# A change to a kernel

A Trainium2 kernel in Tile. Each change is traced through the code before it is run; then its result is given, and at the end why.

## The inputs

From the reference program:

~~~python
D_MODEL = 1024
BATCH = 1
SEQ = 128
DEPTH = 1
DEC_BATCH = 1
DEC_SEQ = 512
PAST_LEN = 128
GRID_W = 64
N_HEADS = 16
N_KV_HEADS = 4
HEAD_DIM = 64
ATT_WIDTH = N_HEADS * HEAD_DIM
KV_WIDTH = N_KV_HEADS * HEAD_DIM
CONV_WIDTH = D_MODEL
CONV_K = 3
D_FF = 2816
Q_BLOCK = 128
ROPE_THETA = 10000.0
AXIS_DIM = HEAD_DIM // 2
N_ADA = 6
EPS = 1e-6
IN_SPLITS = (ATT_WIDTH, KV_WIDTH, KV_WIDTH, CONV_WIDTH, CONV_WIDTH, CONV_WIDTH, D_MODEL, D_MODEL)
IN_WIDTH = 3 * CONV_WIDTH + ATT_WIDTH + 2 * KV_WIDTH + 2 * D_MODEL
kernel_name = "hybrid_diffusion_prefix_gqa_shortconv_step"
_drawn_inputs = setup_inputs
def setup_inputs(seed: int = 0) -> dict:
    key = jax.random.key(seed)
    ks = jax.random.split(key, 24)
    f32 = jnp.float32
    nrm = lambda k, shape, s: (jax.random.normal(k, shape, f32) * s)
    gain = lambda k, shape: 1.0 + 0.05 * jax.random.normal(k, shape, f32)
    return {
        "x_prompt": nrm(ks[0], (BATCH, SEQ, D_MODEL), 1.0),
        "x_sample": nrm(ks[1], (DEC_BATCH, DEC_SEQ, D_MODEL), 1.0),
        "cache_k": nrm(ks[2], (DEC_BATCH, DEPTH, PAST_LEN, N_KV_HEADS, HEAD_DIM), 1.0),
        "cache_v": nrm(ks[3], (DEC_BATCH, DEPTH, PAST_LEN, N_KV_HEADS, HEAD_DIM), 1.0),
        "c": nrm(ks[4], (DEC_BATCH, D_MODEL), 1.0),
        "c_ctx": nrm(ks[5], (D_MODEL,), 1.0),
        "w_ada": nrm(ks[6], (DEPTH, D_MODEL, N_ADA * D_MODEL), 0.5 * D_MODEL ** -0.5),
        "b_ada": nrm(ks[7], (DEPTH, N_ADA * D_MODEL), 0.01),
        "g_pre1": gain(ks[8], (DEPTH, D_MODEL)),
        "g_post1": gain(ks[9], (DEPTH, D_MODEL)),
        "g_pre2": gain(ks[10], (DEPTH, D_MODEL)),
        "g_post2": gain(ks[11], (DEPTH, D_MODEL)),
        "w_in": nrm(ks[12], (DEPTH, D_MODEL, IN_WIDTH), D_MODEL ** -0.5),
        "q_norm": gain(ks[13], (DEPTH, HEAD_DIM)),
        "k_norm": gain(ks[14], (DEPTH, HEAD_DIM)),
        "w_att_out": nrm(ks[15], (DEPTH, ATT_WIDTH, D_MODEL), ATT_WIDTH ** -0.5),
        "conv_w": nrm(ks[16], (DEPTH, CONV_K, CONV_WIDTH), CONV_K ** -0.5),
        "w_conv_out": nrm(ks[17], (DEPTH, CONV_WIDTH, D_MODEL), CONV_WIDTH ** -0.5),
        "w_o": nrm(ks[18], (DEPTH, D_MODEL, D_MODEL), D_MODEL ** -0.5),
        "w_up": nrm(ks[19], (DEPTH, D_MODEL, 2 * D_FF), D_MODEL ** -0.5),
        "conv_ffn": nrm(ks[20], (DEPTH, CONV_K, 2 * D_FF), CONV_K ** -0.5),
        "w_down": nrm(ks[21], (DEPTH, D_FF, D_MODEL), D_FF ** -0.5),
    }
def setup_inputs(seed=0):
    import zlib
    import numpy as np
    out = dict(_drawn_inputs(seed))
    spreads = {}
    factors = {'cache_k': 8.0,
     'cache_v': 8.0,
     'b_ada': 3.529,
     'g_post1': 3.463,
     'g_pre2': 2.903,
     'g_post2': 3.943,
     'q_norm': 8.0}
    for name, (base, spread) in spreads.items():
        noise = np.random.default_rng([zlib.crc32(name.encode()), seed]).standard_normal(out[name].shape)
        drawn = base * np.exp(spread * noise) if base else spread * noise
        out[name] = __import__('jax').numpy.asarray(drawn.astype(out[name].dtype))
    for name, factor in factors.items():
        out[name] = (out[name] * factor).astype(out[name].dtype)
    return out
~~~

## The kernel

This version passes the check below. Parts that the changes do not touch are left out, as marked.

~~~python
import math
from contextlib import ExitStack
import numpy as np
import concourse.bass as bass
import concourse.tile as tile
from concourse import mybir
from concourse.masks import make_identity
from concourse._compat import with_exitstack
F32 = mybir.dt.float32
F32R = mybir.dt.float32r
AF = mybir.ActivationFunctionType
ALU = mybir.AluOpType
AX = mybir.AxisListType
D = 1024
KT = 8
NCTX = 128
NTOK = 640
NT = 5
HD = 64
NH = 16
NKV = 4
# ... lines 22 to 24 left out
HALF = NCOL // 2
NACT = NCOL - 2
NRING = 4
# ... lines 28 to 31 left out
OFF = 192
BLKS = ((0, 320), (320, 640))
ZB = 4
# ... lines 35 to 53 left out
def trunk_layer(ctx, tc, x_prompt, x_sample, cache_k, cache_v, c, c_ctx, w_ada, b_ada, g_pre1, g_post1, g_pre2,
# ... lines 55 to 57 left out
    V, S, G, PE = nc.vector, nc.scalar, nc.gpsimd, nc.tensor
# ... lines 59 to 68 left out
    wp = ctx.enter_context(tc.tile_pool(name="wp", bufs=3))
    ra = ctx.enter_context(tc.tile_pool(name="ra", bufs=1))
    dp = ctx.enter_context(tc.tile_pool(name="dp", bufs=1, space=bass.MemoryType.DRAM))
    early = ExitStack()
    ps = early.enter_context(tc.tile_pool(name="ps", bufs=3, space=bass.MemoryType.PSUM))
    single = ExitStack()
    psa = single.enter_context(tc.tile_pool(name="psa", bufs=1, side="right", space=bass.MemoryType.PSUM))
# ... lines 76 to 81 left out
    def ps2():
        return ps.tile([128, 1024], F32, tag="s2", name=nm("s2"), bufs=3)
    S1 = [psa.tile([128, 512], F32, name=f"s1{x}") for x in "ab"]
    s1_next = [0]
    def ps1():
        s1_next[0] ^= 1
        return S1[1 - s1_next[0]]
# ... lines 89 to 92 left out
    state = {"next": 0, "raw": [], "cut": [], "limit": 10}
    def raw_tile():
        return wp.tile([128, 1024], F32, tag="raw", name=nm("raw"), bufs=3)
    class Unit:
        def __init__(self, parts, n):
            self.parts, self.n = parts, n
        def at(self, k, c0=0, cols=None):
            a = k * self.n + c0
            return tuple(x[:, a:a + (self.n if cols is None else cols)] for x in self.parts)
    def split(raw, eng):
        n = raw.shape[1]
        hi = wp.tile([128, 1024], F32R, tag="whi", name=nm("whi"), bufs=3)
        lo = wp.tile([128, 1024], F32R, tag="wlo", name=nm("wlo"), bufs=3)
        S.activation(hi[:, :n], raw, AF.Copy)
        eng.tensor_tensor(out=lo[:, :n], in0=raw, in1=hi[:, :n].bitcast(F32), op=ALU.subtract)
        return hi, lo
    def fetch(i):
        while len(state["raw"]) < min(i, len(units), state["limit"]):
            w, k0, nk, c0, n = units[len(state["raw"])]
# ... lines 112 to 115 left out
    def cut_upto(m, eng=V):
        while len(state["cut"]) < min(m, len(units), state["limit"]):
            w, k0, nk, c0, n = units[len(state["cut"])]
            raw = state["raw"][len(state["cut"])]
            state["cut"].append(Unit(split(raw[:, :nk * n], eng), n))
    def next_unit(eng=V):
# ... lines 122 to 126 left out
    def mm3(out, ah, al, bh, bl, start, stop):
        PE.matmul(out, ah, bh, start=start, stop=False)
        PE.matmul(out, ah, bl, start=False, stop=False)
        PE.matmul(out, al, bh, start=False, stop=stop)
    def gemm_block(out, unit, xh, xl, blk):
        b0, b1 = BLKS[blk]
# ... lines 133 to 137 left out
        for blk in range(2):
# ... lines 139 to 157 left out
    UH = region(ra, "r0", [KT, NTOK], F32R, "UH")
    UL = region(ra, "r1", [KT, NTOK], F32R, "UL")
# ... lines 160 to 162 left out
        G.tensor_scalar(out=var, in0=ssq, scalar1=inv, scalar2=EPS, op0=ALU.mult, op1=ALU.add)
        G.tensor_tensor(out=r, in0=var, in1=mhalf[:, :n], op=ALU.pow)
# ... lines 165 to 167 left out
    def ada_mm(out, raw, row=0, start=True, stop=True):
# ... lines 169 to 187 left out
    def ada2_fold(acc):
# ... lines 189 to 191 left out
        for which in range(4):
            src = p[:, 16 * which:16 * which + 16].rearrange("p (f r) -> p r f", r=2)
# ... lines 194 to 206 left out
    gp = gates.enter_context(tc.tile_pool(name="gp", bufs=1, side="right"))
    gate0 = gp.tile([128, NTOK], F32, name="gate0")
    atts = ExitStack()
    kvp_ = atts.enter_context(tc.tile_pool(name="kv", bufs=1))
    fixed = ctx.enter_context(ExitStack())
    fixed.enter_context(tc.manual_schedule(engines={mybir.EngineType.PE, mybir.EngineType.Activation, mybir.EngineType.DVE}))
    with tc.tile_pool(name="pro", bufs=2) as pro, tc.manual_schedule(engines={mybir.EngineType.SP}):
# ... lines 214 to 216 left out
        for _ in range(WARM):
            PE.transpose(wps[:, 0:128], ident, ident)
        def load_rows(srcs, eng):
            rows = pro.tile([72, 128], F32, tag="rows", name=nm("rows"), bufs=2)
# ... lines 221 to 257 left out
        xns, rs, xps, pas, es = {}, {}, {}, {}, {}
# ... lines 259 to 270 left out
        def x_copy(t, hf):
            src = xps[t].rearrange("p (k c) -> p k c", c=128)[:, 4 * hf:4 * hf + 4]
            dst = xT[:, 4 * hf:4 * hf + 4, t * 128:(t + 1) * 128]
# ... lines 274 to 277 left out
        def ada1_mm(g, i):
# ... lines 279 to 282 left out
            for k in range(KT):
                j, raw, m = 32 * (k % 4), araws[g][i * n + k * n // KT], k % (KT // n) * 128 * n
                PE.matmul(out[j:j + 32, :], s32[:, 32 * k + 30:32 * k + 62], raw[:, m:m + 128 * n], start=k < 4, stop=k >= 4,
                          tile_position=(0, j))
# ... lines 287 to 310 left out
        KH = kvp_.tile([128, NKV, NTOK], F32R, name="KH")
        KL = kvp_.tile([128, NKV, NTOK], F32R, name="KL")
# ... lines 313 to 317 left out
        def k_done(t, p):
            p = p.rearrange("p (h c) -> p h c", c=128)
            c0 = 0 if t in (0, 5) else t * 128
# ... lines 321 to 355 left out
        kv01, kv23, kv4a = ps2(), ps2(), ps2()
# ... lines 357 to 365 left out
        for f in range(KT):
            g = {0: 2, 2: 3, 4: 4, 5: 5}.get(f - 1)
# ... lines 368 to 373 left out
            if f == 2:
                nc.sync.dma_start(vd[0:NCTX, :], cache_v.rearrange("t h d -> t (h d)"))
                rows2 = load_rows((g_post1, g_pre2, g_post2, conv_w), nc.sync)
                ck = ckrt[:, 0:512].rearrange("p (h i d) -> p h i d", h=NKV, i=2)
# ... lines 378 to 381 left out
                both = [kvp_.tile([128, 9, HD], F32, name=x) for x in ("tabq", "tabk")]
                gains = [x[:, 8:9, :] for x in both]
                tabs = [x[:, 0:8, :].rearrange("p (t s) d -> p t s d", s=2) for x in both]
                for gain, src in zip(gains, (q_norm, k_norm)):
                    nc.sync.dma_start(gain[:, 0, :], src.broadcast_to((128, HD)))
                ada_loads(4, [XT[:, i, :] for i in (0, 1)])
            fetch(min(f + 5, 10))
            if f == 0:
                ada_loads(3, [XT[:, 4, :]] + [araw_tile() for _ in range(3)])
            kv_mm(f, (0, 1))
            if f + 1 < KT:
                g = {0: 1, 1: 2, 3: 3, 5: 4, 6: 5}.get(f)
# ... lines 394 to 399 left out
            if f == KT - 3:
                V.tensor_scalar(out=gains[0], in0=gains[0], scalar1=HD ** -0.5, scalar2=None, op0=ALU.mult)
                for i in range(2):
                    for a in range(2):
                        V.tensor_tensor(out=tabs[i][:, :, 0, a * 32:a * 32 + 32], in0=rt[:, :, 0, a * 32:a * 32 + 32],
                                        in1=gains[i][:, :, a * 32:a * 32 + 32].broadcast_to((128, 4, 32)), op=ALU.mult)
                        for hf in range(2):
                            d0, s0 = a * 32 + hf * 16, a * 32 + (1 - hf) * 16
                            V.tensor_tensor(out=tabs[i][:, :, 1, d0:d0 + 16], in0=rt[:, :, 1, d0:d0 + 16],
                                            in1=gains[i][:, :, s0:s0 + 16].broadcast_to((128, 4, 16)), op=ALU.mult)
            if f == KT - 2:
                cut_upto(9)
                p = ps1()
                k_turn(5, ck, p)
                k_done(5, p)
                ptr = ps1()
                PE.transpose(ptr[:, 0:48], rows2, ident[0:48, 0:48])
                V.tensor_copy(feat[:, 72:120], ptr[:, 0:48])
                V.tensor_scalar(out=feat[:, F_POST1:F_POST2 + KT], in0=feat[:, F_POST1:F_POST2 + KT], scalar1=D ** 0.5, scalar2=None,
                                op0=ALU.mult)
        state["next"] = KT
    AH = region(ra, "r2", [KT, NTOK], F32R, "AH")
    AL = region(ra, "r3", [KT, NTOK], F32R, "AL")
    with tc.tile_pool(name="att", bufs=2) as at:
        PT = at.tile([128, 6, 2, NTOK], F32, name="PT", bufs=1)
        CT = at.tile([128, 4, 128], F32, name="CT", bufs=1)
        flat = PT.rearrange("p s h c -> p s (h c)")
        VS = flat[:, 5].rearrange("p (t c) -> p t c", t=NT)
        def quads(x):
            return x.rearrange("p k c -> p (k c)").bitcast(F32).rearrange("p (c d) -> p c d", d=HD)
        VR = [quads(x) for x in (AL[:, 4:6], AL[:, 6:8], KH[:, 0:2], KL[:, 0:2])]
        VC = AH[:, 6:8].rearrange("p k c -> p (k c)")[:, 0:1024].bitcast(F32).rearrange("p (c d) -> p c d", d=256)
        def v_load(dst, src):
            for i in range(4):
                nc.sync.dma_start(dst[32 * i:32 * i + 32], src.rearrange("(c a) d -> a c d", a=32))
        def v_group(g):
            v_load(VR[g], vd[0:NTOK, g * HD:(g + 1) * HD])
        def rotate(pz, t, i, out, tm, eng=G):
            z = pz.rearrange("p (h d) -> p h d", d=HD)
            if t == 0:
                V.tensor_tensor(out=out, in0=z, in1=gains[i].broadcast_to((128, 4, HD)), op=ALU.mult)
                return
            z5, t5 = z.rearrange("p h (a s e) -> p h a s e", a=2, s=2), tm.rearrange("p h (a s e) -> p h a s e", a=2, s=2)
            sn = tabs[i][:, t - 1, 1, :].rearrange("p (a s e) -> p a s e", a=2, s=2)
            for hf in range(2):
                V.tensor_tensor(out=t5[:, :, :, hf, :], in0=z5[:, :, :, 1 - hf, :],
                                in1=sn[:, :, hf, :].unsqueeze(1).broadcast_to((128, 4, 2, 16)), op=ALU.mult)
            V.tensor_tensor(out=out, in0=z, in1=tabs[i][:, t - 1:t, 0, :].broadcast_to((128, 4, HD)), op=ALU.mult)
            eng.tensor_tensor(out=out, in0=out, in1=tm, op=ALU.add)
        def squares(pz):
            sq = at.tile([128, 4, HD], F32, tag="z", name=nm("sq"), bufs=ZB)
            S.activation(sq, pz.rearrange("p (h d) -> p h d", d=HD), AF.Square)
            return sq
        def factors(sq, rstd):
            ssq = at.tile([128, 4], F32, tag="ssq", name=nm("ssq"), bufs=NT)
            V.reduce_sum(ssq, sq, axis=AX.X)
            G.tensor_scalar(out=ssq, in0=ssq, scalar1=1.0 / HD, scalar2=EPS, op0=ALU.mult, op1=ALU.add)
            G.tensor_tensor(out=rstd, in0=ssq, in1=mhalf[:, :4], op=ALU.pow)
        QH, QL, rq, qfs = {}, {}, {}, {}
        def q_begin(g):
            rq[g] = at.tile([128, NT, 4], F32, tag="rq", name=nm("rq"), bufs=2)
        def q_room(g, t):
            x = at.tile([128, 2, 2, 128], F32R, tag="Q", name=nm("Q"), bufs=4)
            QH[g, t], QL[g, t] = x[:, 0], x[:, 1]
            return QH[g, t], QL[g, t]
        def q_part(pz, g, t, ks):
            sl = slice(t * 128, (t + 1) * 128)
            for k in ks:
                mm3(pz, UH[:, k, sl], UL[:, k, sl], *state["cut"][KT + 2 * g + k // 4].at(k % 4), k == 0, k == KT - 1)
        def q_rotate(pz, g, t, eng=G):
# ... lines 470 to 475 stand in the diff
                PE.transpose(p[:, i * 128:(i + 1) * 128], qfs[g, t][:, 2 * i:2 * i + 2].rearrange("p h d -> p (h d)"), ident)
            src = p[:, 0:256].rearrange("p (i c) -> p i c", i=2)
            qh, ql = q_room(g, t)
            S.activation(qh, src, AF.Copy)
            def low():
                V.tensor_tensor(out=ql, in0=src, in1=qh.bitcast(F32), op=ALU.subtract)
            return low
        def q_turn_both(g):
            p = ps2()
            return [q_turn(g, t, p[:, 512 * t:512 * t + 512]) for t in range(2)]
        def scores(outs, g, t, pi, kh, kl, ks):
            for n, (kk, q) in enumerate(((kh, QH[g, t]), (kl, QH[g, t]), (kh, QL[g, t]))):
                for h in range(2):
                    rows = slice(64 * h, 64 * h + 64)
                    PE.matmul(outs[h], q[rows, pi, :], kk[rows, g, ks], start=n == 0, stop=n == 2, tile_position=(64 * h, 0))
        q_begin(0)
        next_unit()
        next_unit()
        acc = both[1].rearrange("p a d -> p (a d)")[:, 0:256]
# ... lines 495 to 501 stand in the diff
        def ring_load(upto):
            while at_ring[0] < min(upto, len(ring)):
                kind, i = ring[at_ring[0]]
                if kind == "a":
                    ada2_load(i)
                else:
                    state["limit"] = i + 1
                    fetch(i + 1)
                at_ring[0] += 1
        def ring_used(n):
            at_ring[1] += n
            ring_load(at_ring[1] + 3)
        def ada_use(i, p=None):
            p = ada2_mm(i, p)
            ring_used(2)
            return lambda: ada2_keep(i, p, acc)
        ring_load(3)
        warm = at.tile([128, 1], F32, name="warm", bufs=1)
        S.activation(warm, mhalf[:, 0:1], AF.Exp)
        kds, kfs, rks, sqs, pzs = {}, {}, {}, {}, {}
        def k_rotate(t):
            kf, tm = (flat[:, t, 256 * i:256 * i + 256].rearrange("p (h d) -> p h d", d=HD) for i in range(2))
            kds[t] = flat[:, t, 512:1024].rearrange("p (b s d) -> p b s d", s=2, d=HD)
            kfs[t] = kf
            rks[t] = at.tile([128, 4], F32, tag="rk", name=nm("rk"), bufs=NT)
            rotate(kvp[t][:, 0:256], t, 1, kf, tm, V if t in (1, 3) else G)
        def k_copies(t):
            sqs[t] = squares(kvp[t][:, 0:256])
            S.activation(VS[:, t, :], kvp[t][:, 256:512], AF.Copy)
            r = NTOK if t == 0 else t * 128
            nc.sync.dma_start(vd[r:r + 128, :], VS[:, t, :])
            if t == 0:
                nc.sync.dma_start(new_v.rearrange("t h d -> t (h d)"), VS[:, 0, :])
        def k_factors(t):
            factors(sqs.pop(t), rks[t])
        def k_double(t):
            if t == 1:
                for i in range(2):
                    G.tensor_tensor(out=kds[t][:, :, i, :], in0=kfs[t], in1=rks[t].unsqueeze(2).broadcast_to((128, NKV, HD)), op=ALU.mult)
                return
            for h in range(NKV):
                S.activation(kds[t][:, h], kfs[t][:, h:h + 1, :].broadcast_to((128, 2, HD)), AF.Copy, scale=rks[t][:, h:h + 1])
            if t == 0:
                nc.sync.dma_start(new_k, kds[t][:, :, 0, :])
        def k_into(t):
            p = ps2()[:, 0:512]
            k_turn(t, kds[t], p)
            k_done(t, p)
        def q_first(t):
            pzs[t] = ps1()[:, 0:256]
            q_part(pzs[t], 0, t, range(KT))
        def q_rotate_first(t):
            q_rotate(pzs[t], 0, t, V)
            sqs["q", t] = squares(pzs[t])
        def q_factors(t):
            factors(sqs.pop(("q", t)), rq[0][:, t, :])
        def small(tag, n=1, bufs=4):
            return at.tile([128, n], F32, tag=tag, name=nm(tag), bufs=bufs)
        def cut_hi(i):
# ... lines 561 to 567 stand in the diff
            def __init__(self, g, n=None):
                self.g, self.n, self.ctx = g, n, n is None
                if self.ctx:
                    p = ps2().rearrange("p (h i c) -> p h i c", h=2, c=128)
                    for i in range(2):
                        scores([p[:, h, i, :] for h in range(2)], g, 0, i, KCH, KCL, slice(0, 128))
                    self.sc = p[:, :, 0:2, :].rearrange("p h i c -> p i h c")
                    self.pr, self.sm = self.room([128, 4, 128]), small("smc", 4, 1)
                else:
                    qh, self.pi = n // 4, n % 2
                    self.t = 1 + 2 * qh + (qh ^ (n // 2 % 2))
                    self.slot = n if qh == 0 else (4, 5, 2, 3)[n - 4]
                    both = [ps2(), ps2()]
# ... lines 581 to 610 stand in the diff
        class Values:
# ... lines 612 to 652 stand in the diff
        k_rotate(2)
        k_factors(0)
        k_copies(2)
        k_rotate(4)
        k_factors(2)
        k_copies(4)
        q_rotate_first(0)
        k_rotate(1)
        k_factors(4)
        k_double(0)
        k_copies(1)
        q_first(1)
        k_rotate(3)
        k_factors(1)
        k_copies(3)
        v_load(VC, vd[NTOK:NTOK + NCTX, :])
        v_group(0)
        keep = ada_use(0, ps2())
        p = ps2()[:, 0:512]
        k_turn(0, kds[0], p)
        q_first(2)
# ... lines 674 to 679 stand in the diff
        sqs["q", 1] = squares(pzs[1])
# ... lines 681 to 686 stand in the diff
        q_rotate(pzs[2], 0, 2, V)
        k_into(4)
# ... lines 689 to 696 stand in the diff
        low()
        q_part(pz, 0, 3, range(4, KT))
        last.exps(0)
# ... lines 700 to 809 stand in the diff
        if i >= 2 and len(pools) == 1:
            early.close()
            pools.append(ctx.enter_context(tc.tile_pool(name="pb", bufs=1, space=bass.MemoryType.PSUM)))
        return pools[i >= 2].tile([128, 512], F32, tag=f"b{i}", name=nm(f"b{i}"))
    cut, raws, pair, TT = {}, {}, {}, {}
    def hi_of(key, raw, to=None):
        n = raw.shape[1]
        if to is None:
            to = tuple(wp.tile([128, 1024], F32R, tag=x, name=nm(x), bufs=3)[:, :n] for x in ("whi", "wlo"))
        cut[key] = (raw, *to)
        S.activation(to[0], raw, AF.Copy)
    def lo_of(key):
        raw, hi, lo = cut[key]
        V.tensor_tensor(out=lo, in0=raw, in1=hi.bitcast(F32), op=ALU.subtract)
    def block(out, key, half, right, start, stop):
        _, hi, lo = cut[key]
        wh, wl = (y[:, half * 512:half * 512 + 512] for y in (hi, lo))
        th, tl = TT[right]
        for k in range(4):
            ws = slice(k * 128, (k + 1) * 128)
            for n, (p, q) in enumerate(((wh, th), (wh, tl), (wl, th))):
                PE.matmul(out, p[:, ws], q[:, k, :], start=start and k == 0 and n == 0, stop=stop and k == 3 and n == 2,
                          skip_group_check=True)
    def temp(tag):
        return sm_.tile([128, HALF], F32, tag=tag, name=nm(tag), bufs=1)
    def copied(j, tag, b, n=HALF):
        t = pair[j, tag] = temp(tag)[:, 0:n]
        S.activation(t, pair[j][b], AF.Copy)
    def added(dst, j, tag, b):
        V.tensor_tensor(out=dst, in0=pair[j][b], in1=pair.pop((j, tag)), op=ALU.add)
    def minus(out, a, b):
        V.tensor_tensor(out=out, in0=a, in1=b, op=ALU.subtract)
    def minus_both(out, a, b):
        V.scalar_tensor_tensor(out=out, in0=a, scalar=-1.0, in1=b, op0=ALU.mult, op1=ALU.subtract)
    RIGHT = {"A11": "B11", "A12": "B21", "S2": "T2", "S1": "T1", "S3": "T3", "S4": "B22", "A22": "T4"}
    PLACE = {"A11": (0, 0), "A12": (0, 1), "S1": (1, 0), "S2": (1, 1), "S3": (2, 0), "S4": (2, 1), "A22": (3, 0)}
    HT = NTOK // 2
    WA = rb.tile([128, 4 * NTOK], F32, tag="r7a", name="WA")
    WB = rb.tile([128, 3328], F32, tag="r7b", name="WB")
    MS = WB[:, 2 * NTOK:2 * NTOK + 2048]
    ROWS = [WA[:, i * NTOK:(i + 1) * NTOK] for i in range(4)] + [WB[:, i * NTOK:(i + 1) * NTOK] for i in range(4)]
    for i in range(2):
        for h in range(2):
            TT[f"mB{i + 1}{h + 1}"] = tuple(x[:, 4 * i:4 * i + 4, h * HT:(h + 1) * HT] for x in (UH, UL))
    for name, tag in (("T1", "r5a"), ("T2", "r5b"), ("T3", "r6a"), ("T4", "r6b")):
# ... lines 855 to 859 left out
    def whole(out, name):
        hi, lo = TT["m" + name]
        V.tensor_tensor(out=out, in0=hi.bitcast(F32), in1=lo.bitcast(F32), op=ALU.add)
    def right_of(name, x):
        hi, lo = TT["m" + name]
        S.activation(hi, x, AF.Copy)
        V.tensor_tensor(out=lo, in0=x, in1=hi.bitcast(F32), op=ALU.subtract)
# ... lines 867 to 870 left out
    def plain_gemm(n, hi, lo, xh, xl):
        outs = []
        for h, (b0, b1) in enumerate(BLKS):
            outs.append(bank((2 * n + h) % 8)[:, 0:HT])
            for k in range(KT):
                ws = slice(k * 128, (k + 1) * 128)
                mm3(outs[h], hi[:, ws], lo[:, ws], xh[:, k, b0:b1], xl[:, k, b0:b1], k == 0, k == KT - 1)
# ... lines 878 to 886 left out
    def col_load(key, w, c0):
        raw = raws[key] = raw_tile()
        nc.sync.dma_start(raw.rearrange("p (k c) -> p k c", c=128), w[:, c0:c0 + 128].rearrange("(k p) c -> p k c", p=128))
    def mload(n):
# ... lines 891 to 893 left out
        elif n < 2 * NP + KT:
            col_load(("v", n - 2 * NP), w_conv_out, (n - 2 * NP) * 128)
    def msums(m):
        a1, a2 = raws["m", m, 0], raws["m", m, 1]
        s1, s2, s3, s4 = (MS[:, i * 512:(i + 1) * 512] for i in range(4))
        def add(out, a, b):
            V.tensor_tensor(out=out, in0=a, in1=b, op=ALU.add)
        def both():
            add(s1, a2[:, 0:512], a2[:, 512:1024])
            add(s3, a1[:, 0:512], a2[:, 0:512])
        return both, lambda: add(s2, s1, a1[:, 0:512]), lambda: add(s4, s2, a1[:, 512:1024])
    def mhi(m, part):
        src = {0: raws["m", m, 0], 1: MS[:, 0:1024], 2: MS[:, 1024:2048], 3: raws["m", m, 1][:, 512:1024]}[part]
        hi_of(("m", m, part), src)
# ... lines 908 to 910 left out
    def mix(m, extra):
# ... lines 912 to 914 left out
        def step(x):
            b = 1 if x == "A12" else 2 if x in ("S1", "S4") else 0
            part, half = PLACE[x]
            block(pair["m", m][b], ("m", m, part), half, "m" + RIGHT[x], x in ("A11", "A12", "S1"), True)
        def more(i):
            for f in extra.get(i, ()):
# ... lines 921 to 924 left out
        more(0)
# ... lines 926 to 939 left out
        adds = msums(nxt) if nxt else None
# ... lines 941 to 970 left out
    for j in range(KT):
# ... lines 972 to 978 left out
        elif j == 7:
            adds = msums(0)
# ... lines 981 to 988 left out
        for out, (b0, b1) in zip(outs, BLKS):
# ... lines 990 to 1005 left out
        S.activation(x, x, AF.Sigmoid, scale=sign)
# ... lines 1007 to 1010 left out
    for m, (x, i) in enumerate(PAIRS):
# ... lines 1012 to 1014 left out
        before = PAIRS[m - 1] if m else (None, None)
        e, o = 2 * before[1] if m else 0, 2 * before[1] + 1 if m else 0
        if before[0] in ("GA", "GC"):
# ... lines 1018 to 1023 left out
        elif before[0] == "X":
            c0, c1, y0, y1 = ROWS[:4]
# ... lines 1026 to 1032 left out
        elif before[0] == "B":
            c0, c1, y0, y1, b0, b1 = ROWS[:6]
# ... lines 1035 to 1048 left out
    for j in range(KT):
# ... lines 1050 to 1057 left out
        _, hi, lo = cut["v", j]
        outs = plain_gemm(j + 2, hi, lo, BH, BL)
        sg = ROWS[j]
        for out, (b0, b1) in zip(outs, BLKS):
            times(sg[:, b0:b1], out, sg[:, b0:b1])
        V.tensor_tensor(out=sg, in0=sg, in1=MA[:, j, :], op=ALU.add)
# ... lines 1064 to 1069 left out
    UFS = [x[:, 0:4 * NCOL].rearrange("p (k c) -> p k c", c=NCOL) for x in r7]
# ... lines 1071 to 1085 left out
    def right_hi(name, src, a=0, b=HALF):
        S.activation(TT[name][0][:, :, a:b], QUAD[src][:, :, a:b], AF.Copy)
    def right_lo(name, src, a=0, b=HALF):
        V.tensor_tensor(out=TT[name][1][:, :, a:b], in0=QUAD[src][:, :, a:b], in1=TT[name][0][:, :, a:b].bitcast(F32), op=ALU.subtract)
# ... lines 1090 to 1105 left out
        V.tensor_scalar(out=neg, in0=neg, scalar1=-1.0, scalar2=None, op0=ALU.mult)
# ... lines 1107 to 1110 left out
        G.tensor_scalar(out=ssq[t][:, 0:1], in0=ssq[t][:, 0:1], scalar1=D * EPS, scalar2=None, op0=ALU.add)
    def scaled(t, i):
        cs = slice(i * 512, (i + 1) * 512)
        V.tensor_tensor(out=TX[:, 2 + t % 2, cs], in0=(PA, PB)[i][t], in1=WR[:, 1 if t == 0 else 0, cs], op=ALU.mult)
# ... lines 1115 to 1120 left out
        G.tensor_tensor(out=r, in0=r, in1=mhalf[:, 0:1], op=ALU.pow)
# ... lines 1122 to 1126 left out
        V.scalar_tensor_tensor(out=h, in0=TX[:, 2 + t % 2, :], scalar=roots[t], in1=h, op0=ALU.mult, op1=ALU.add)
# ... lines 1128 to 1132 left out
        V.tensor_scalar(out=TX[:, t % 2, :], in0=WR[:, 2 + t % 3, :], scalar1=roots[t], scalar2=None, op0=ALU.mult)
        if t + 3 < NT:
            row_load(t + 3)
    turned = {}
# ... lines 1137 to 1140 left out
    def modulated(t, hf):
        row = 1 if t == 0 else 0
        c0 = 1 if t == 0 else 2 + t * 128
        for k in range(4):
            f = 4 * hf + k
            dst, src = UFS[hf][:, k, c0:c0 + 128], turned[t, hf][:, k * 128:(k + 1) * 128]
            sc, sh = mod[:, 1, row, f:f + 1], mod[:, 2, row, f:f + 1]
# ... lines 1148 to 1156 left out
    room = {}
# ... lines 1158 to 1178 left out
    def plain_copy(j, tok, i):
        dst = crows(j)[i][:, tok * HALF:(tok + 1) * HALF]
        S.activation(dst, plain_out[j, tok, i], AF.Copy, scale=(1.0, -1.0)[i])
    def sums(j):
        if "s" not in room:
            room["s"] = rb.tile([128, 4, 512], F32, tag="r5b", name="SUM")
        s, r = room["s"], raws[j].rearrange("p i c -> p (i c)")
        a21, a11, a12 = r[:, 0:512], r[:, 1024:1536], r[:, 1536:2048]
        return (lambda: V.tensor_tensor(out=s[:, 0:3:2, :], in0=a21.unsqueeze(1).broadcast_to((128, 2, 512)),
                                        in1=r[:, 512:1536].rearrange("p (i c) -> p i c", i=2), op=ALU.add),
                lambda: V.tensor_tensor(out=s[:, 1, :], in0=s[:, 0, :], in1=a11, op=ALU.add),
                lambda: V.tensor_tensor(out=s[:, 3, :], in0=s[:, 1, :], in1=a12, op=ALU.add))
    def left(j, part):
        r = raws[j].rearrange("p i c -> p (i c)")
        if part in (0, 3):
            return r[:, 1024:2048] if part == 0 else r[:, 512:1024]
        return room["s"][:, 2 * part - 2:2 * part, :].rearrange("p i c -> p (i c)")
    def product(j, x):
        b = 1 if x in ("A12", "S1", "S4") else 0
        part, half = PLACE[x]
        block(pair[j][b], (j, part), half, RIGHT[x], x in ("A11", "A12", "S1"), True)
    def acts(j):
        if "y" not in room:
            room["y"] = region(rb, "r7a", [4, NCOL], F32, "Y")
            room["act"] = [rb.tile([128, NRING, NACT], F32R, tag=f"r6{x}", name=f"ACT{x}") for x in "ab"]
# ... lines 1204 to 1218 left out
        V.tensor_tensor(out=ys[0], in0=ys[0], in1=ys[1], op=ALU.mult)
# ... lines 1220 to 1224 left out
    def act_lo(j, eng=V):
        ys, parts = acts(j)
        eng.tensor_tensor(out=parts[1], in0=ys[0], in1=parts[0].bitcast(F32), op=ALU.subtract)
# ... lines 1228 to 1230 left out
            raw = dn["raw"][q] = raw_tile()
            nc.sync.dma_start(raw.rearrange("p (k c) -> p k c", c=512),
                              w_down[q * 256:(q + 1) * 256, 0:512].rearrange("(k p) c -> p k c", p=128))
    def down_hi(q):
        if "wd" not in room:
            room["wd"] = rb.tile([128, 2, 1024], F32R, tag="r7b", name="WD")
        S.activation(room["wd"][:, 0, :], dn["raw"][q], AF.Copy)
    def down_lo(q, eng=V):
        hi, lo = (room["wd"][:, i, :] for i in range(2))
        eng.tensor_tensor(out=lo, in0=dn["raw"][q], in1=hi.bitcast(F32), op=ALU.subtract)
    def wd_step(pm, t, act, w, start, stop):
        c0 = 0 if t == 0 else 1 + t * 128
        mm3(pm, act[0][:, c0:c0 + 128], act[1][:, c0:c0 + 128], *w, start, stop)
    def down(k, late=False):
# ... lines 1245 to 1251 left out
        for n, (i, h) in enumerate(((0, 0), (0, 1), (1, 0))):
            for t in range(NT):
                c0 = 0 if t == 0 else 1 + t * 128
                PE.matmul(dn["pms"][t], acts(k)[1][i][:, c0:c0 + 128], w[h], start=False, stop=n == 2 and k == NJ - 1)
    def strassen(j):
# ... lines 1257 to 1288 left out
        if nxt:
            adds = sums(nxt)
# ... lines 1291 to 1333 left out
    half = {}
    def half_load(q):
        raw = raws["o", q] = raw_tile()
# ... lines 1337 to 1340 left out
        half[q] = Unit(cut["o", q][1:], 512)
# ... lines 1342 to 1453 left out
    adds = right_sums(0, HALF)
# ... lines 1455 to 1470 left out
    adds = sums(2)
# ... lines 1472 to 1522 left out
        V.tensor_tensor(out=EX[:, t, cs], in0=pm, in1=G2[:, row, cs], op=ALU.mult)
# ... lines 1524 to 1528 left out
        G.tensor_tensor(out=second, in0=second, in1=first, op=ALU.add)
        G.tensor_tensor(out=second, in0=second, in1=mhalf[:, 0:1], op=ALU.pow)
# ... lines 1531 to 1603 left out
def kernel(**inputs):
# ... lines 1605 to 1614 left out
    for name, a in arrays.items():
        args.append(nc.dram_tensor(name, a.shape, _mybir.dt.from_np(a.dtype), kind="ExternalInput").ap())
    for i, (shape, dtype) in enumerate(_OUTS):
        dt = _mybir.dt.from_np(_np.dtype(dtype))
        args.append(nc.dram_tensor(f"out_{i}_dram", shape, dt, kind="ExternalOutput").ap())
# ... lines 1620 to 1623 left out
~~~

## The check

Each version is built for the chip and then run in the instruction-level simulator with its race detector on. The run must end, and the outputs must be finite and agree with the reference within bounds. A version can fail by a data race, a semaphore race, a deadlock, NaN or inf, wrong values, a read of memory that it has not written, or a refusal by the build. The simulator fills memory that was never written with NaN and refuses most reads of bytes that still belong to an earlier tile. Tile gives a tile its slot at its first write; tiles of one tag take their slots in the order in which the code first writes them, while other ready work may be reordered; a deadlock over slots is found when the kernel is built.

## Change 1, to the kernel above

~~~diff
--- before.py
+++ after.py
@@ -470,6 +470,8 @@
             tm = at.tile([128, 4, HD], F32, tag="z", name=nm("zt"), bufs=ZB)
             qf = qfs[g, t] = at.tile([128, 4, HD], F32, tag="qf", name=nm("qf"), bufs=2)
             rotate(pz, t, 0, qf, tm, eng)
+        def q_scale(g, t, eng=G):
+            eng.tensor_tensor(out=qfs[g, t], in0=qfs[g, t], in1=rq[g][:, t, :].unsqueeze(2).broadcast_to((128, 4, HD)), op=ALU.mult)
         def q_turn(g, t, p=None):
             p = ps1() if p is None else p
             for i in range(2):
@@ -495,7 +497,7 @@
         def ada_raws(a, b):
             return [("a", i) for i in range(2 * a, 2 * b)]
         ring = ada_raws(0, 1)
-        order = ["u10", 1, "u11", 2, "u12", 3, 4, "u13", 5, 6, "u14", 7, 8, "u15", 9, 10, "u16", 11, 12, 13, 14, "u17", 15, "u18"]
+        order = ["u10", 1, "u11", 2, "u12", 3, 4, "u13", 5, 6, "u14", 7, 8, "u15", 9, 10, "u16", 11, 12, "u17", 13, 14, "u18", 15]
         for x in order:
             ring += ada_raws(x, x + 1) if isinstance(x, int) else [("u", int(x[1:]))]
         at_ring = [0, 0]
@@ -561,7 +563,7 @@
             raw = state["raw"][i]
             hi, lo = (wp.tile([128, 1024], F32R, tag=x, name=nm(x), bufs=3) for x in ("whi", "wlo"))
             S.activation(hi, raw, AF.Copy)
-            V.tensor_tensor(out=lo, in0=raw, in1=hi.bitcast(F32), op=ALU.subtract)
+            G.tensor_tensor(out=lo, in0=raw, in1=hi.bitcast(F32), op=ALU.subtract)
             state["cut"].append(Unit((hi, lo), units[i][4]))
             ring_used(1)
         class Step:
@@ -581,30 +583,26 @@
                     for b0, b1 in BLKS:
                         scores([x[:, OFF + b0:OFF + b1] for x in both], g, self.t, self.pi, KH, KL, slice(b0, b1))
                     self.sc = [x[:, OFF:OFF + NTOK] for x in both]
-                    self.pr, self.sm = self.room([128, 2, NTOK]), small("sm", 2)
+                    self.pr, self.sm = self.room([128, 2, NTOK]), small("sm", 2, 3)
             def room(self, shape):
                 return at.tile(shape, F32, tag="pr", name=nm("pr"), bufs=2)
             def exps(self, h):
                 if self.ctx:
                     mx = small("mxc", 4, 1)
                     V.tensor_reduce(out=mx.rearrange("p (i h) -> p i h", h=2), in_=self.sc, axis=AX.X, op=ALU.max, negate=True)
-                    V.tensor_tensor(out=mx, in0=mx, in1=rq[self.g][:, 0, :], op=ALU.mult)
                     for i in range(4):
-                        S.activation(self.pr[:, i, :], self.sc[:, i // 2, i % 2, :], AF.Exp, bias=mx[:, i:i + 1],
-                                     scale=rq[self.g][:, 0, i:i + 1], accum_out=self.sm[:, i:i + 1])
+                        S.activation(self.pr[:, i, :], self.sc[:, i // 2, i % 2, :], AF.Exp, bias=mx[:, i:i + 1], accum_out=self.sm[:, i:i + 1])
                     return
-                mx, low = small("mx"), small("mr")
+                mx = small("mx", 1, 2)
                 V.tensor_reduce(out=mx, in_=self.sc[h], axis=AX.X, op=ALU.max, negate=True)
-                rs = rq[self.g][:, self.t, 2 * self.pi + h:2 * self.pi + h + 1]
-                S.activation(low, mx, AF.Copy, scale=rs)
-                S.activation(self.pr[:, h, :], self.sc[h], AF.Exp, bias=low, scale=rs, accum_out=self.sm[:, h:h + 1])
+                S.activation(self.pr[:, h, :], self.sc[h], AF.Exp, bias=mx, accum_out=self.sm[:, h:h + 1])
             def shares(self):
                 V.reciprocal(self.sm, self.sm)
                 if self.ctx:
                     G.tensor_tensor(out=self.pr, in0=self.pr, in1=self.sm.unsqueeze(2).broadcast_to((128, 4, 128)), op=ALU.mult)
                     return
-                for h in range(2):
-                    G.tensor_tensor(out=self.pr[:, h, :], in0=self.pr[:, h, :], in1=self.sm[:, h:h + 1].broadcast_to((128, NTOK)), op=ALU.mult)
+                G.tensor_tensor(out=self.pr[:, 0, :], in0=self.pr[:, 0, :], in1=self.sm[:, 0:1].broadcast_to((128, NTOK)), op=ALU.mult)
+                S.activation(self.pr[:, 1, :], self.pr[:, 1, :], AF.Copy, scale=self.sm[:, 1:2])
             def turned(self):
                 dst = CT.rearrange("p h c -> p (h c)") if self.ctx else flat[:, self.slot]
                 V.transpose(dst, self.pr.rearrange("p h c -> p (h c)"))
@@ -612,41 +610,66 @@
             def __init__(self, g, half):
                 self.g, self.half = g, half
                 self.p = ps2()
-            def out(self, i, h, a, b):
+            def out(self, i, side, a, b):
                 o = 512 * (i % 2) if i < 2 else 0
-                return (self.p if i < 2 else S1[i - 2])[64 * h:64 * h + 64, o + a:o + b]
+                return (self.p if i < 2 else S1[i - 2])[64 * side:64 * side + 64, o + a:o + b]
             def own(self):
-                ct = CT.rearrange("p (i h) (j b) -> p h j i b", h=2, b=32)
+                ct = CT.rearrange("p m (j b) -> p j m b", b=32)
                 for j in range(4):
                     for i in range(4):
                         rows = slice(32 * i, 32 * i + 32)
-                        for h in range(2):
-                            PE.matmul(self.out(i, h, 0, 64), VC[rows, j, self.g * HD:(self.g + 1) * HD], ct[rows, h, j], start=j == 0,
-                                      stop=j == 3, tile_position=(32 * i, 64 * h))
-            def part(self, blocks):
+                        PE.matmul(self.out(i, j % 2, 0, 128), VC[rows, j, self.g * HD:(self.g + 1) * HD], ct[rows, j], start=j < 2,
+                                  stop=j >= 2, tile_position=(32 * i, 64 * (j % 2)))
+            def part(self, pairs):
                 s0 = 2 * self.half
-                for c in blocks:
+                for n in pairs:
                     for i in range(4):
                         rows = slice(32 * i, 32 * i + 32)
-                        for h in range(2):
-                            PE.matmul(self.out(i, h, 64, 192), VR[self.g][rows, c, :], PT[rows, s0:s0 + 4, h, 32 * c:32 * c + 32],
-                                      start=c == 0, stop=c == 19, tile_position=(32 * i, 64 * h))
-            def views(self):
-                a, q, c0 = (64, 2, 384) if self.half else (0, 3, 0)
-                dst = [x[:, 2 * self.g:2 * self.g + 2, c0:c0 + 128 * q].rearrange("p k (q i b) -> p i q k b", q=q, i=4) for x in (AH, AL)]
-                for i in range(2):
-                    yield S1[i][:, a:192].rearrange("p (q k b) -> p q k b", k=2, b=32), [x[:, 2 + i] for x in dst]
-                src = self.p.rearrange("p (e c) -> p e c", e=2)[:, :, a:192].rearrange("p e (q k b) -> p q k e b", k=2, b=32)
-                yield src, [x[:, 0:2].rearrange("p e q k b -> p q k e b") for x in dst]
+                        for c in (2 * n, 2 * n + 1):
+                            PE.matmul(self.out(i, c % 2, 128, 384), VR[self.g][rows, c, :], PT[rows, s0:s0 + 4, :, 32 * c:32 * c + 32],
+                                      start=n == 0, stop=n == 9, tile_position=(32 * i, 64 * (c % 2)))
+            def ends(self):
+                q, c0 = (2, 384) if self.half else (3, 0)
+                return q, [x[:, 2 * self.g:2 * self.g + 2, c0:c0 + 128 * q] for x in (AH, AL)]
+            def rooms(self):
+                a, q = (128, 2) if self.half else (0, 3)
+                w, s0 = 384 - a, 4 if self.half else 0
+                room = PT[:, s0:s0 + 2].rearrange("p s h c -> p (s h c)")
+                odd = room[0:64, 0:4 * w].rearrange("p (i c) -> p i c", i=4)
+                self.all = room[:, 4 * w:6 * w].rearrange("p (k c) -> p k c", k=2)
+                dst = self.all.rearrange("p k (q i b) -> p i q k b", q=q, i=4)
+                both = self.p.rearrange("p (e c) -> p e c", e=2)[:, :, a:384]
+                return a, odd, dst, both
+            def copies(self, i):
+                a, odd, dst, both = self.rooms()
+                if i < 2:
+                    S.activation(odd[:, 2 + i], S1[i][64:128, a:384], AF.Copy)
+                else:
+                    S.activation(odd[:, 0:2], both[64:128], AF.Copy)
+            def adds(self, i):
+                a, odd, dst, both = self.rooms()
+                for h in range(2):
+                    rows = slice(64 * h, 64 * h + 64)
+                    if i < 2:
+                        x, y = (z.rearrange("p (q k h b) -> p h q k b", h=2, k=2, b=32)[:, h] for z in (S1[i][0:64, a:384], odd[:, 2 + i]))
+                        V.tensor_tensor(out=dst[rows, 2 + i], in0=x, in1=y, op=ALU.add)
+                    else:
+                        x, y = (z.rearrange("p e (q k h b) -> p h q k e b", h=2, k=2, b=32)[:, h] for z in (both[0:64], odd[:, 0:2]))
+                        V.tensor_tensor(out=dst[rows, 0:2].rearrange("p e q k b -> p q k e b"), in0=x, in1=y, op=ALU.add)
+            def sums(self):
+                for i in (1, 0, 2):
+                    self.copies(i)
+                for i in (1, 0, 2):
+                    self.adds(i)
             def high(self):
-                for src, (hi, lo) in self.views():
-                    S.activation(hi, src, AF.Copy)
-            def low(self):
-                for src, (hi, lo) in self.views():
-                    V.tensor_tensor(out=lo, in0=src, in1=hi.bitcast(F32), op=ALU.subtract)
-        def gate_part(p, c0, c1, ks):
+                _, (hi, lo) = self.ends()
+                S.activation(hi, self.all, AF.Copy)
+            def low(self, eng=G):
+                _, (hi, lo) = self.ends()
+                eng.tensor_tensor(out=lo, in0=self.all, in1=hi.bitcast(F32), op=ALU.subtract)
+        def gate_part(p, c0, c1, ks, u=16):
             for k in ks:
-                mm3(p, *state["cut"][16].at(k), UH[:, k, c0:c1], UL[:, k, c0:c1], k == 0, k == KT - 1)
+                mm3(p, *state["cut"][u].at(k), UH[:, k, c0:c1], UL[:, k, c0:c1], k == 0, k == KT - 1)
         q_first(0)
         k_rotate(0)
         k_copies(0)
@@ -674,6 +697,7 @@
         k_factors(3)
         q_factors(0)
         keep()
+        q_scale(0, 0)
         q_rotate(pzs[1], 0, 1, V)
         k_double(2)
         k_done(0, p)
@@ -681,6 +705,7 @@
         k_double(4)
         k_double(1)
         q_factors(1)
+        q_scale(0, 1)
         k_into(2)
         for low in q_turn_both(0):
             low()
@@ -689,8 +714,11 @@
         k_double(3)
         sqs["q", 2] = squares(pzs[2])
         pz = ps1()[:, 0:256]
+        other = s1_next[0]
         q_part(pz, 0, 3, range(4))
         last = Step(0)
+        q_factors(2)
+        q_scale(0, 2, V)
         k_into(1)
         k_into(3)
         low = q_turn(0, 2)
@@ -700,110 +728,138 @@
         last.shares()
         v_group(1)
         def third(pz=pz):
-            q_factors(2)
             q_rotate(pz, 0, 3)
             sq = squares(pz)
-            third_after.append(lambda: factors(sq, rq[0][:, 3, :]))
+            third_after.append(lambda: (factors(sq, rq[0][:, 3, :]), q_scale(0, 3)))
         third_after = []
         after = []
-        n_ada, v = 1, None
+        n_ada = 1
         q_begin(1)
-        CUTS = {(0, 1): 10, (0, 2): 11, (0, 6): 12, (1, 1): 13, (1, 6): 14, (2, 1): 15, (2, 6): 16, (3, 6): 17}
-        BLK = {3: 0, 4: 1, 8: 2}
+        CUTS = {(0, 1): 10, (0, 2): 11, (0, 5): 12, (1, 0): 13, (1, 5): 14, (2, 0): 15, (2, 5): 16, (3, 0): 17, (3, 5): 18}
+        TURNS = {0: 4, 2: 3, 4: 5, 5: 6, 7: 7}
+        TF = {2: 3, 4: 4, 5: 5, 7: 6, 8: 7}
+        QS = {2: 5, 3: 6, 4: 7, 7: 9, 8: 8}
+        QF = {1: 4, 3: 5, 4: 6, 5: 7, 7: 9, 8: 8}
+        BLK = {3: 0, 4: 1}
+        ORDER = {0: "A T x0 l F t K s c".split(), 1: "V x0 x1 t s".split(),
+                 2: "c1 c0 c2 A a1 a0 T x0 a2 x1 l Q t H s L K R v".split(), 3: "x0 x1 F t Q s R".split(),
+                 4: "T x0 x1 l F t Q s R".split(), 5: "A T x0 x1 l F t K s c".split(), 6: "V x0 x1 t s".split(),
+                 7: "c1 c0 c2 A a1 a0 T x0 a2 x1 l Q t H s L K R".split(), 8: "x0 x1 F t Q s R".split()}
+        FIRST = {1: "x0 x1 third t Q s R c 3 F".split(), 2: "A T x0 x1 l t K s c".split(), 5: "A T x0 x1 l F t K Q s R c".split(),
+                 6: "V x0 x1 F t s".split(), 8: "T x0 x1 l F t Q s R".split()}
+        LAST = {3: "x0 x1 F t G s g".split(), 4: "x0 x1 F t G s g".split(), 5: "A x0 x1 F t K s c".split(),
+                7: "c1 c0 c2 A a1 a0 x0 a2 x1 t H s L K".split(), 8: "x0 x1 F t s".split()}
+        v, qt, pz, held, low = None, None, None, None, None
         for g in range(NKV):
-            if g and g + 1 < NKV:
+            more = g + 1 < NKV
+            if g and more:
                 q_begin(g + 1)
             for i in range(0 if g else 1, 9):
                 st = Step(g, i - 1 if i else None)
-                more = g + 1 < NKV
-                turn = {0: (g, 2), 3: (g, 3), 4: (g, 4), 5: (g + 1, 0), 8: (g + 1, 1)}.get(i)
-                qt = {0: (g, 4), 3: (g + 1, 0), 4: (g + 1, 1), 5: (g + 1, 2), 8: (g + 1, 3)}.get(i)
-                if (g, i) == (0, 2):
-                    qt = (0, 4)
-                turn, qt = (x if x and x[0] < NKV else None for x in (turn, qt))
-                blk = BLK.get(i) if not more else None
-                low = q_turn(*turn) if turn else None
-                if i == 1 and g:
-                    v = Values(g - 1, 1)
-                    v.part(range(10))
-                elif i == 2 and g:
-                    v.part(range(10, 20))
-                elif i == 6:
-                    v = Values(g, 0)
-                    v.own()
-                    v.part(range(9))
-                elif i == 7:
-                    v.part(range(9, 20))
-                for h in range(1 if st.ctx else 2):
-                    st.exps(h)
-                if low:
-                    low()
-                if (g, i) == (0, 1):
-                    third()
-                last.turned()
-                if qt:
-                    pz = ps1()[:, 0:256]
-                    q_part(pz, *qt, range(KT))
-                if blk is not None:
-                    c0, c1 = 256 * blk, min(256 * blk + 256, NTOK)
-                    pz = ps1()[:, 0:c1 - c0]
-                    gate_part(pz, c0, c1, range(KT))
-                for f in after:
-                    f()
-                after = []
-                keep = None
-                if i in (2, 4, 7) or (i == 0 and g):
-                    keep = ada_use(n_ada, S1[0][:, 256:384] if i == 7 or (i == 2 and g) else None)
-                    n_ada += 1
-                out = v if i == 7 or (i == 2 and g) else None
-                if out:
-                    out.high()
-                st.shares()
-                if out:
-                    out.low()
-                if keep:
-                    keep()
-                if (g, i) in CUTS:
-                    cut_hi(CUTS[g, i])
-                if qt:
-                    q_rotate(pz, *qt)
-                    sq = squares(pz)
-                    after.append(lambda sq=sq, qt=qt: factors(sq, rq[qt[0]][:, qt[1], :]))
-                if (g, i) == (0, 1):
-                    after += third_after
-                if blk is not None:
-                    S.activation(gate0[:, c0:c1], pz, AF.Copy)
-                if (g, i) == (2, 1):
-                    v_group(2)
-                    v_group(3)
-                last = st
+                for x in (FIRST.get(i) if g == 0 and i in FIRST else LAST.get(i) if not more and i in LAST else ORDER[i]):
+                    if x == "T":
+                        turn = (TF if g == 0 else TURNS)[i]
+                        low = q_turn(g + turn // NT, turn % NT, S1[1]) if g + turn // NT < NKV else None
+                    elif x == "l":
+                        if low:
+                            low()
+                    elif x == "A":
+                        keep = ada_use(n_ada, S1[1][:, 384:512])
+                        n_ada += 1
+                    elif x == "K":
+                        keep()
+                    elif x == "V":
+                        if g or i == 6:
+                            v = Values(g if i == 6 else g - 1, int(i != 6))
+                            if i == 6:
+                                v.own()
+                            v.part(range(10))
+                    elif x in ("c0", "c1", "c2"):
+                        if v:
+                            v.copies(int(x[1]))
+                    elif x in ("a0", "a1", "a2"):
+                        if v:
+                            v.adds(int(x[1]))
+                    elif x == "H":
+                        if v:
+                            v.high()
+                    elif x == "L":
+                        if v:
+                            v.low()
+                        v = None
+                    elif x in ("x0", "x1"):
+                        st.exps(int(x[1]))
+                    elif x == "t":
+                        last.turned()
+                        last = None
+                    elif x == "s":
+                        st.shares()
+                        last = st
+                    elif x == "Q":
+                        q = (QF if g == 0 else QS)[i]
+                        qt = (g + q // NT, q % NT) if g + q // NT < NKV else None
+                        if qt:
+                            pz = S1[0 if (g, i) != (0, 1) else other][:, 0:256]
+                            q_part(pz, *qt, range(KT))
+                    elif x == "R":
+                        if qt:
+                            q_rotate(pz, *qt)
+                            held = (squares(pz), qt)
+                    elif x == "F":
+                        if held:
+                            sq, qt = held
+                            factors(sq, rq[qt[0]][:, qt[1], :])
+                            q_scale(*qt)
+                        held, qt = None, None
+                    elif x == "third":
+                        third()
+                    elif x == "3":
+                        third_after[0]()
+                    elif x == "c":
+                        if (g, i) in CUTS:
+                            cut_hi(CUTS[g, i])
+                    elif x == "G":
+                        blk = BLK[i]
+                        pz = S1[0][:, 0:256]
+                        gate_part(pz, 256 * blk, 256 * blk + 256, range(KT))
+                    elif x == "g":
+                        S.activation(gate0[:, 256 * blk:256 * blk + 256], pz, AF.Copy)
+                    elif x == "v":
+                        if g == 2:
+                            v_group(2)
+                            v_group(3)
+                    else:
+                        raise KeyError(x)
         assert 2 * n_ada == 4 * KT and at_ring[0] == len(ring)
         state["limit"], state["next"] = 1 << 20, 18
-        gate1 = ps2()
+        gate1 = ps2()[:, OFF:OFF + NTOK]
         def gate1_part(blk, ks):
             b0, b1 = BLKS[blk]
             for k in ks:
-                mm3(gate1[:, OFF + b0:OFF + b1], *state["cut"][17].at(k), UH[:, k, b0:b1], UL[:, k, b0:b1], k == 0, k == KT - 1)
+                mm3(gate1[:, b0:b1], *state["cut"][17].at(k), UH[:, k, b0:b1], UL[:, k, b0:b1], k == 0, k == KT - 1)
         fetch(20)
+        pz = S1[0][:, 0:128]
+        gate_part(pz, 512, NTOK, range(KT))
+        S.activation(gate0[:, 512:], pz, AF.Copy)
         gate1_part(0, range(KT))
         ada2_fold(acc)
         last.turned()
         S.activation(warm, mhalf[:, 0:1], AF.Sigmoid)
         cut_upto(19)
-        gate1_part(1, range(2))
+        gate1_part(1, range(3))
         v = Values(NKV - 1, 1)
-        for n in range(3):
-            v.part(range(7 * n, min(7 * n + 7, 20)))
-            gate1_part(1, range(2 * n + 2, 2 * n + 4))
+        v.part(range(10))
+        v.sums()
+        gate1_part(1, range(3, KT))
         v.high()
-        v.low()
+        v.low(V)
     atts.close()
     rb = ctx.enter_context(tc.tile_pool(name="rb", bufs=1))
     MA = region(rb, "r4", [KT, NTOK], F32, "MA")
     S.activation(MA[:, KT - 2, :], gate0, AF.Sigmoid)
     gates.close()
     sm_ = ctx.enter_context(tc.tile_pool(name="sm", bufs=2))
-    S.activation(MA[:, KT - 1, :], gate1[:, OFF:OFF + NTOK], AF.Sigmoid)
+    S.activation(MA[:, KT - 1, :], gate1, AF.Sigmoid)
     single.close()
     pools = [ctx.enter_context(tc.tile_pool(name="pa", bufs=1, side="right", space=bass.MemoryType.PSUM))]
     def bank(i):
~~~

### Trace

1. Hunks in order.
 - `q_scale`: in-place GpSimd (or V) multiply of `qfs[g, t]` by `rq`.
 - `order`: the tail of the ring list, u17 and u18 moved.
 - `cut_hi`: the `lo` subtract moves from V to G.
 - `Step`: `sm` has 3 slots, `mx` 2, `mr` is gone, Exp has no scale, half of `shares` goes to ScalarE.
 - `Values`: sides are now key-block parity, columns 0:128 and 128:384, `rooms` inside PT, `copies`, `adds`, `high`, `low`. `gate_part` gains `u`.
 - Prologue: `q_scale` for t = 0, 1, 2 and `other = s1_next[0]`.
 - Main loop: token lists `ORDER`, `FIRST`, `LAST` with fixed places in S1[0] and S1[1].
 - Tail: gate0's last block, `gate1` as a slice, `v.sums()`, `v.low(V)`.

2. Is every q scaled once, after its factors and before its turn? In the prologue `q_factors(0)`, `q_scale(0, 0)`, `q_factors(1)`, `q_scale(0, 1)` stand before `q_turn_both(0)`, and `q_scale(0, 2, V)` before `q_turn(0, 2)`.
 Group 0: third and R at i=1 make (0,3) and (0,4), and "3" and "F" scale them. T at 2 and 4 turn them. Q at 3, 4, 5 make (1,0), (1,1), (1,2), scaled at 4, 5, 6 and turned at 5, 7, 8. Q at 7 and 8 make (1,4) and (1,3), scaled at 8 and next 0, turned at next 0 and 2.
 Group 1 on: Q at 2, 3, 4 scaled at 3, 4, 5, turned at 4, 5, 7. Each F precedes its T. In lists with both, F precedes Q, so `held, qt = None, None` does not erase a new `qt`. In group 3, Q yields None and R skips.

3. Does removing the Exp scale keep the values? The scores now come from scaled q, `mx` is their negated maximum, and `bias=mx` subtracts it. The context step does the same with four columns. The result is the same softmax.

4. Slots of `qf` (2). Pairs live at R: (0,3),(0,4); then (0,4),(1,0) after T2; (1,0),(1,1) after T4; (1,1),(1,2) after T5; (1,2),(1,4) after T7; (1,4),(1,3) after T8. In a middle group, T4 precedes R4 and T7 precedes R7. Never three.
 Slots of `Q` (4): (0,4) reuses (0,0)'s; (1,0) that of (0,1), last read by Step 2; (1,1) that of (0,2), read by Step 4; (1,2) that of (0,4), or of (0,3), whose Step 8 is already issued above T. Later, (2,0) takes (1,1)'s at i=4, last used at 2, and (2,1) takes (1,2)'s at i=5, last used at 4. No cycle.
 Tag `z` (4): zt, sq, zt, sq at i=1 fill it exactly; zt is released by the add in `rotate`, and "3" and F release both sq. `pr` (2): each list writes x0 while only `last` is live, and t frees it. It closes.

5. Does the ring's consumption match its list? Start: ada 0. (0,1) u10; (0,2) 1, u11; (0,5) 2, u12; (0,7) 3; (1,0) 4, u13; (1,2) 5; (1,5) 6, u14; 7, 8, u15; 9, 10, u16; (2,7) 11; (3,0) 12, u17; (3,2) 13; (3,5) 14, u18; (3,7) 15. This is `order` exactly, and `n_ada` ends at 16, so `2 * n_ada == 4 * KT` is 32 = 32.
 Tags `whi`/`wlo` (3): 11 takes 8's place after Q at (0,1); 13 takes 10's after (0,8); 16 takes 13's; 17 takes 14's after (2,8); 18 takes 15's. Unit 16 stays live for the late gate block, leaving 16, 17, 18: three. `cut_upto(19)` then has nothing left to do.

6. PSUM of `ps2` (3 slots). Step 6 takes two and `Values` the third, which Step 5's exps released. Step 7's two come free at x0, x1 of i=6, which are later in the ScalarE and VectorE order but wait on nothing in Step 7. `v.p` ends at c2 and a2 of i=7, before Step 8. At the tail `gate1` and the last `Values` use two slots. No cycle.

7. S1 sharing. At (0,1), `pz` is S1[1-n] and `other` is n; `q_turn(0, 2)` used S1[n], whose `low()` was issued earlier. So Q does not overwrite the unread `pz` of `third`.
 At i=7, "c1 c0 c2 A a1 a0 T … Q": T writes S1[1] 0:256 after a1, Q writes S1[0] after a0, A writes columns 384:512, outside 0:384. May the `start` of T clear ada's sums? It clears bits, not data, as the Trainium skill's PSUM page says, and ada's group has ended. K reads intact data. Tile serialises the same-bank pairs.

8. `Values` accumulation. Row tiles i = 0..3 go to p bank 0, p bank 1, S1[0], S1[1], so no two row tiles share a bank. For `own`, `start=j < 2` opens side 0 at j=0 and side 1 at j=1, which are partitions 0–63 and 64–127, different quadrants. `part` starts at n=0 and stops at n=9, c = 0..19. Its `start` clears the bits of the finished `own` columns but leaves their data.
 `out(i, side, 128, 384)` is 256 columns; PT's slice is 4 × 2 × 32 = 256. `own` is 4 × 32 = 128.

9. Layout of `adds`. Half 0: w = 384 = 3·2·2·32; half 1: w = 256 = 2·2·2·32. Order (q k h b) matches slots (tile, pi, h), and m = 2·pi + h in CT. `dst` is (q i b) = q·4·32. Head h lands on rows 64h and plane 2g+pi, as in the attention width.
 Are the operands legal? x lies in PSUM and y in SBUF, one PSUM input, with both starts at partition 0; only the output starts at 64, and here its start need not match the inputs'. For e: x and y fold to (q k), e, b; `dst` folds e with b, leaving q, k, (e b). Three free dimensions each.
 `copies` moves 64 partitions from start 64 to 0, on ScalarE. GpSimd's `low`, `q_scale` and `cut_hi` touch SBUF only.

10. Room bytes. Half 0 uses slots 0 and 1: 6·384 = 2304 of 2560 columns. V at i=6 has read them, and they are rewritten by `turned` at i=2 and i=3 of the next group, after H and L. Half 1 uses slots 4 and 5: 1536 columns, next written at i=6. `odd` occupies 0:4w and `all` 4w:6w, so they are disjoint. Every element of `all` is written by i, h, q, k before `high` reads it. Slots 2 and 3 are rewritten from t at i=8, after V.

11. Are slots filled before V? At i=6, slots 0..3 come from Steps 1..4, turned by i=5. At i=1, Step 8's slot 3 was turned at i=0. VR[0] and VR[1] lie in AL planes 4:8, overwritten by groups 2 and 3 only, after their use. VC in AH 6:8 falls to group 3's `high` at i=7, after `own` at 6. `v_group(2)` and `(3)` at (2,2) overwrite K groups 0 and 1, already scored, and precede (2,6).

12. Tail. gate0 gets 0:256, 256:512 and 512:640 from unit 16. `gate1[:, b0:b1]` is tile columns 192:512 and 512:832, one bank each, the second with k ranges 0–2 and 3–7. The readers use the new slice directly. `ada2_mm` and lines 697–699 are left out; no step rests on them beyond the 128-column place given.

13. No fault was found. The riskiest new access is the room inside PT slots 0 and 1, closed by `v.part(range(10))` at i=6 having read all four slots and by `turned` not returning to slot 0 until i=2. Next is S1's sharing, closed by a1 and a0 standing before T and Q. The forecast is that the version runs and agrees with the reference.

Verdict before the run: it passes the check (chance of passing: 85 in 100).

### Result

The version passed the check.

## Why change 1 passed

A near version deadlocked:

~~~text
DeadlockException: Deadlock detected!
Tile raw_238_1682 (needed by I-1683, InstDMACopy from kernel.py::167) is waiting for a slot of tag 'raw' of pool 'wp' (bufs=3); all of that tag's slots are held by raw_210_1501, raw_231_1654, raw_232_1656.
Tile whi_236_1678 (needed by I-1680, InstActivation from kernel.py::565) is waiting for a slot of tag 'whi' of pool 'wp' (bufs=3); all of that tag's slots are held by whi_148_1081, whi_162_1149, whi_195_1335.
Tile s2_246_1791 (needed by I-1793, InstMatmult from kernel.py::492) is waiting for a slot of tag 's2' of pool 'ps' (bufs=3); all of that tag's slots are held by s2_239_1684, s2_240_1685, s2_243_1700.
[cut]
~~~

From that version to this one:

~~~diff
--- before.py
+++ after.py
@@ -737,8 +737,8 @@
         q_begin(1)
         CUTS = {(0, 1): 10, (0, 2): 11, (0, 5): 12, (1, 0): 13, (1, 5): 14, (2, 0): 15, (2, 5): 16, (3, 0): 17, (3, 5): 18}
-        TURNS = {0: 2, 2: 4, 4: 3, 5: 5, 7: 6}
-        TF = {2: 3, 4: 4, 5: 5, 7: 6}
-        QS = {2: 3, 3: 5, 4: 6, 7: 7, 8: 9}
-        QF = {1: 4, 3: 5, 4: 6, 7: 7, 8: 9}
+        TURNS = {0: 4, 2: 3, 4: 5, 5: 6, 7: 7}
+        TF = {2: 3, 4: 4, 5: 5, 7: 6, 8: 7}
+        QS = {2: 5, 3: 6, 4: 7, 7: 9, 8: 8}
+        QF = {1: 4, 3: 5, 4: 6, 5: 7, 7: 9, 8: 8}
         BLK = {3: 0, 4: 1}
         ORDER = {0: "A T x0 l F t K s c".split(), 1: "V x0 x1 t s".split(),
@@ -746,6 +746,7 @@
                  4: "T x0 x1 l F t Q s R".split(), 5: "A T x0 x1 l F t K s c".split(), 6: "V x0 x1 t s".split(),
                  7: "c1 c0 c2 A a1 a0 T x0 a2 x1 l Q t H s L K R".split(), 8: "x0 x1 F t Q s R".split()}
-        FIRST = {1: "x0 x1 third t Q s R c 3 F".split(), 2: "A T x0 x1 l t K s c".split()}
-        LAST = {3: "x0 x1 F t G s g".split(), 4: "T x0 x1 l F t G s g".split(), 5: "A x0 x1 F t K s c".split(),
+        FIRST = {1: "x0 x1 third t Q s R c 3 F".split(), 2: "A T x0 x1 l t K s c".split(), 5: "A T x0 x1 l F t K Q s R c".split(),
+                 6: "V x0 x1 F t s".split(), 8: "T x0 x1 l F t Q s R".split()}
+        LAST = {3: "x0 x1 F t G s g".split(), 4: "x0 x1 F t G s g".split(), 5: "A x0 x1 F t K s c".split(),
                 7: "c1 c0 c2 A a1 a0 x0 a2 x1 t H s L K".split(), 8: "x0 x1 F t s".split()}
         v, qt, pz, held, low = None, None, None, None, None
~~~

The place most easily broken is `cut_hi(13)` at (1,0). Tag `whi` has three slots, then held by units 10, 11 and 12, so 13 needs unit 10 released. `q_part` reads `state["cut"][KT + 2 * g + k // 4]`, so units 10 and 11 serve every q tile of group 1. Now `8: 8` in `QF` makes (1,3) at (0,8), before that cut. `8: 8` in `QS` does the same for cuts 15 and 17.

The near version had `2: 3` in `QS`, so (1,3) was multiplied only at (1,2), after the cut. Its `whi_236` waits at `cut_hi` on `whi_148`, `whi_162` and `whi_195`, likely units 10, 11 and 12. ScalarE is in fixed order, so the exps of the step at (1,1) stand behind that cut. By the name counter `s2_239` and `s2_240` are that step's scores and `s2_243` its `Values`. `s2_246`, the scores of (1,2), therefore waits, and PE never reaches the q product that would release unit 10. The `raw` wait is likely a consequence.

The deciding rule, a slot passes on only after its tile's last reader, comes from the message and the code.

On a chip. No chip run of this version is shown, and a pass in the simulator leaves that open.

The trace in hindsight. The forecast was right. Step 5 decided it: "13 takes 10's after (0,8)", and likewise 17 after (2,8); step 4's slot counts recount correctly. The last step instead ranked the PT rooms as the riskiest access.

Step 2 is false in "In lists with both, F precedes Q": `FIRST[1]` is "x0 x1 third t Q s R c 3 F", where Q precedes F. There R has already stored `qt` in `held`, so nothing is lost.

The pass settles, for the simulator, the slot orders and the S1 and PT sharing. Step 12 set `ada2_mm` aside as left out. It is false in "lines 697–699 are left out": they are printed, as `low()`, `q_part(pz, 0, 3, range(4, KT))` and `last.exps(0)`, and nothing in the verdict turns on it.

To carry over. When products are rescheduled around weight tiles in a three-slot tag, check that every reader of the oldest tile is issued before the cut that takes its slot, following the fixed engine orders.
